# A change to a kernel

A Trainium2 kernel in raw Bass. Each change is traced through the code before it is run; then its result is given, and at the end why.

## The inputs

From the reference program:

~~~python
D_MODEL = 1024
BATCH = 1
SEQ = 512
DEPTH = 2
N_EVEN = (DEPTH + 1) // 2
N_ODD = DEPTH // 2
POOL_WINDOWS = (2, 4, 8, 16)
POOL_GROUPS = 4
POOL_WIDTH = D_MODEL // 2
POOL_GDIM = POOL_WIDTH // POOL_GROUPS
SGU_GROUPS = 4
SGU_WIDTH = D_MODEL // 2
SGU_GDIM = SGU_WIDTH // SGU_GROUPS
SGU_CHUNK = 128
EVEN_IN = POOL_WIDTH + 2 * SGU_WIDTH
EVEN_MIX = POOL_WIDTH + SGU_WIDTH
NSA_HEADS = 8
NSA_KV_GROUPS = 2
NSA_HPG = NSA_HEADS // NSA_KV_GROUPS
NSA_HEAD_DIM = 64
NSA_WIDTH = NSA_HEADS * NSA_HEAD_DIM
NSA_KV_WIDTH = NSA_KV_GROUPS * NSA_HEAD_DIM
CMP_BLOCK = 32
CMP_STRIDE = 16
CMP_HIDDEN = 128
SEL_BLOCK = 64
SEL_TOPK = 16
WINDOW = 512
Q_BLOCK = 128
FORCE_SCORE = 1.0e4
ROPE_THETA = 500000.0
ROPE_DIM = NSA_HEAD_DIM // 4
RET_HEADS = 4
RET_HEAD_DIM = 128
RET_WIDTH = RET_HEADS * RET_HEAD_DIM
RET_CHUNK = 128
RET_THETA = 10000.0
ODD_IN = NSA_WIDTH + 6 * NSA_KV_WIDTH + 3 * NSA_HEADS + 4 * RET_WIDTH
ODD_MIX = NSA_WIDTH + RET_WIDTH
NEG_INF = -1.0e30
SEG = 128
def setup_inputs(seed=0):
    out = dict(first_inputs(seed))
    for name, value in second_inputs(seed + 1).items():
        if name != "x":
            out[name + "_2"] = value
    return out
def setup_inputs(seed=0):
    import zlib
    import numpy as np
    out = dict(_drawn_inputs(seed))
    spreads = {}
    factors = {'ev_sgu_ln_b': 4.5,
     'od_cmp_k_pos': 8.0,
     'attn_norm_2': 3.878,
     'out_norm_dil_2': 5.611,
     'out_norm_fox_2': 5.974,
     'ffn_norm_2': 7.216,
     'b_router_group_2': 8.0,
     'b_router_expert_2': 8.0,
     'final_norm_2': 2.728}
    for name, (base, spread) in spreads.items():
        noise = np.random.default_rng([zlib.crc32(name.encode()), seed]).standard_normal(out[name].shape)
        drawn = base * np.exp(spread * noise) if base else spread * noise
        out[name] = __import__('jax').numpy.asarray(drawn.astype(out[name].dtype))
    for name, factor in factors.items():
        out[name] = (out[name] * factor).astype(out[name].dtype)
    return out
~~~

## The kernel

This version passes the check below. Parts that the changes do not touch are left out, as marked.

~~~python
import numpy as np
from contextlib import ExitStack
import concourse.bass as bass
from concourse import mybir
fp32 = mybir.dt.float32
fp32r = mybir.dt.float32r
bf16 = mybir.dt.bfloat16
i32 = mybir.dt.int32
ALU = mybir.AluOpType
ACT = mybir.ActivationFunctionType
AX = mybir.AxisListType
P = 128
D = 1024
T = 512
MT = T // P
KT = D // P
# ... lines 17 to 21 left out
DH = 64
NH = 8
# ... lines 24 to 35 left out
QC, KC_, VC_, KS_, VS_, KW_, VW_, GT_ = 0, 512, 640, 768, 896, 1024, 1152, 1280
RQ_, RK_, RV_, RG_ = 1304, 1816, 2328, 2840
QA_, KA_, VA_, QF_, KF_, VF_, FP_ = 0, 512, 1024, 1536, 2048, 2560, 3072
TW = 640
class Chain:
    def __init__(self, eng, sem, base=0):
        self.eng, self.sem, self.n = eng, sem, base
# ... lines 43 to 47 left out
def program(nc, a, out):
    h2_dram = nc.dram_tensor("h2_rows", [T, D], fp32).ap()
    slot_dram = nc.dram_tensor("expert_rows", [NB * HB, D], fp32).ap()
    bias_dram = nc.dram_tensor("distance_bias", [NH, TW], fp32).ap()
    ctx = ExitStack()
    with ctx:
        def sb(name, shape, dt=fp32):
            return ctx.enter_context(nc.sbuf_tensor(name, shape, dt))
        def sem(name):
            return ctx.enter_context(nc.semaphore(name))
# ... lines 58 to 61 left out
        OPS_R = nc.alloc_sbuf_tensor_at("OPS_R", [P, 2 * KT, T], fp32r, offset=OPS_AT)
# ... lines 63 to 65 left out
        HTH, HTL = OPS_R[:, 0:KT], OPS_R[:, KT:2 * KT]
        BIAS = OPS[:, KT:KT + NH]
        X = sb("X", [P, MT, D])
        Y = sb("Y", [P, MT, D])
        Z = sb("Z", [P, MT * OD])
        ST_AT = -(-nc.sbuf_base // 32) * 32
        sb("st_area", [P, 2112])
        ST = nc.alloc_sbuf_tensor_at("ST", [P, 2112], fp32, offset=ST_AT)
        ST_R = nc.alloc_sbuf_tensor_at("ST_R", [P, 2112], fp32r, offset=ST_AT)
        WK = sb("WK", [P, 3072])
# ... lines 76 to 78 left out
        SIL = WK[:, 0:1536].rearrange("p (s n) -> p s n", s=3)
        RAW = WK[:, 2048:3072].rearrange("p (s n) -> p s n", s=2)
        GP = sb("GP", [P, 2, D])
        STG = sb("STG", [P, 1056])
        ident = sb("ident", [P, P])
        ones = sb("ones", [P, P])
# ... lines 85 to 89 left out
        gains = sb("gains", [P, 7, KT])
        stat = sb("stat", [P, 64])
        PB = ctx.enter_context(nc.psum_tensor("PB", [P, 8, 512], fp32))
# ... lines 93 to 99 left out
        chunks = []
# ... lines 101 to 112 left out
        def split_chunk(eng, name, n, it=0):
# ... lines 114 to 121 left out
        def split_to(eng, name, n):
            for c in range(split_done[name], min(n, len(chunks))):
                if chunks[c]["words"]:
                    split_chunk(eng, name, c)
            split_done[name] = max(n, split_done[name])
        def wait_split(eng, n, it=0):
            eng.wait_ge(s_wlo, it * 3 + chunks[n]["splits"])
        def parts(n):
            o, w = (n % 3) * WR, chunks[n]["words"]
            return RING_R[:, o + HW:o + HW + w], RING_R[:, o:o + w]
        def product(o, x, w, start, stop):
            nc.tensor.matmul(o, x[0], w[0], start=start, stop=False)
            nc.tensor.matmul(o, x[0], w[1], start=False, stop=False)
            return nc.tensor.matmul(o, x[1], w[0], start=False, stop=stop)
# ... lines 136 to 142 left out
        class Sig:
            def __init__(self, name, total):
                if name not in shared:
                    shared[name] = [sem(name), 0]
                self.sem, self.base = shared[name]
                shared[name][1] += total
            def at(self, v):
                return self.sem, v + self.base
# ... lines 151 to 164 left out
            def squares(self, act, m):
                if self.src_by_tile:
                    act.wait_ge(self.ready[0][m], 16)
                else:
                    act.wait_ge(self.ready[0], self.ready[1](m))
                for i, (c0, c1) in enumerate(self.parts):
                    nc.scalar.activation(SIL[:, 0:2, :].rearrange("p a b -> p (a b)")[:, 0:c1 - c0],
                                         self.src[:, m, c0:c1], ACT.Square,
                                         accum_out=stat[:, 8 * i + m:8 * i + m + 1]).then_inc(self.sq.sem, 1)
                    act.wait_ge(*self.sq.at(m * len(self.parts) + i + 1))
                    nc.scalar.activation(stat[:, 16 + 8 * i + m:17 + 8 * i + m], stat[:, 8 * i + m:8 * i + m + 1],
                                         ACT.Sqrt, bias=stat[:, 60:61], scale=1.0 / (c1 - c0)).then_inc(self.stats.sem, 1)
# ... lines 177 to 189 left out
            def rows_scaled(self, dve, m):
                dve.wait_ge(*self.rec.at(m + 1))
                turned = lambda x: x.rearrange("q (p k) -> q p k", k=KT)
                nc.vector.scalar_tensor_tensor(Y[:, m, :].rearrange("q (k p) -> q p k", k=KT), turned(self.src[:, m, :]),
                                               stat[:, 32 + m:33 + m], turned(self.rows), ALU.mult, ALU.mult
                                               ).then_inc(self.xn.sem, 1)
            def reciprocals(self, dve, m):
                np_ = len(self.parts)
                for i in range(np_):
                    dve.wait_ge(*self.stats.at(m * np_ + i + 1))
                    nc.vector.reciprocal(stat[:, 32 + 8 * i + m:33 + 8 * i + m],
                                         stat[:, 16 + 8 * i + m:17 + 8 * i + m]).then_inc(self.rec.sem, 1)
# ... lines 202 to 339 left out
        class Down:
# ... lines 341 to 363 left out
                def chunk_ready(j):
                    wait_split(pe, self.n0 + j)
                    if self.ffn:
                        pe.wait_ge(*self.xlo.at(j + 1))
                    else:
                        for k in (2 * j, 2 * j + 1):
                            self.ready_k(pe, self.order[k])
                def tile(j, kk, m):
                    wh, wl = [x.rearrange("p (k n) -> p k n", n=D) for x in parts(self.n0 + j)]
                    n, k = 2 * j + kk, self.order[2 * j + kk]
                    for hf in range(2):
                        c, w = slice(m * P, (m + 1) * P), slice(hf * 512, (hf + 1) * 512)
                        t = product(PB[:, 2 * m + hf, :], (HTH[:, k % KT, c], HTL[:, k % KT, c]),
                                    (wh[:, kk, w], wl[:, kk, w]), start=(n == 0), stop=(n == self.nk - 1))
                    return t
# ... lines 379 to 430 left out
            def squares(self, act, m):
                act.wait_ge(*self.mm.at(m + 1))
                nc.scalar.activation(SIL[:, 0:2, :], PB[:, 2 * m:2 * m + 2, :], ACT.Square,
                                     accum_out=stat[:, m:m + 1]).then_inc(self.sq.sem, 1)
                act.wait_ge(*self.sq.at(m + 1))
                nc.scalar.activation(stat[:, 48 + m:49 + m], stat[:, m:m + 1], ACT.Sqrt,
                                     bias=stat[:, 60:61], scale=1.0 / D).then_inc(self.st.sem, 1)
            def added(self, dve, m):
# ... lines 439 to 488 left out
            def rows_act(self, act, norm):
                self.splits(act, "act")
                for m in range(MT):
                    norm.squares(act, m)
            def rows_dve(self, dve, norm):
# ... lines 494 to 515 left out
            def ready(self):
                return self.xr.sem, lambda m: self.xr.base + m + 1
# ... lines 518 to 558 left out
                def tile(it, k):
                    n, last = self.n0 + k, isinstance(it, int) and it * 3 + k == FT - 1
                    wait_split(pe, n, it)
                    pe.wait_ge(*self.hid.at(it * 3 + (k + 1)))
                    w = [x.rearrange("p (t k n) -> p t k n", t=2, k=KT) for x in parts(n)]
                    for t in range(2):
                        for kk in range(KT):
                            x = products(k, t, kk, w, slice(0, T))
                            if last and (t, kk) == (1, 1):
                                x.then_inc(self.rows01.sem, 1)
                        x.then_inc((self.gm if t == 0 else self.um).sem, 1)
# ... lines 570 to 573 left out
                def tile(it, k):
                    act.wait_ge(*self.gm.at(it * 3 + (k + 1)))
                    act.wait_ge(*self.hid.at(it * 3 + (k + 1)))
                    nc.scalar.activation(SIL[:, k, :], PB[:, BANK[k], :], ACT.Silu).then_inc(self.sl.sem, 1)
                    split_chunk(act, "act", self.n0 + k + 2, it)
# ... lines 579 to 584 left out
                def tile(it, k):
                    split_chunk(dve, "dve", self.n0 + k + 2, it)
                    if isinstance(it, int) and it * 3 + k == FT - 1:
                        down.split_hidden(dve, "dve", 0)
                    dve.wait_ge(*self.sl.at(it * 3 + (k + 1)))
                    dve.wait_ge(*self.um.at(it * 3 + (k + 1)))
                    nc.vector.tensor_tensor(Zt[:, bass.ds(it * 3 + k, 1), :].rearrange("p a t -> p (a t)"),
                                            PB[:, BANK[k] + 1, :], SIL[:, k, :], ALU.mult).then_inc(self.hid.sem, 1)
# ... lines 593 to 597 left out
        def wait_gain(eng, r):
            eng.wait_ge(s_gain[r % 2], 16 * (r // 2 + 1))
        def load_gain(eng, r):
            src = gain_rows[r].rearrange("(a n) -> a n", a=1).to_broadcast([P, D])
# ... lines 602 to 685 left out
        def even_act(act):
            act.wait_ge(e_bn, 2 * MT)
            nc.scalar.activation(stat[:, 40:44], bnag[:, :, 1], ACT.Sqrt, bias=stat[:, 61:62], scale=1.0).then_inc(e_sd.sem, 1)
            for g in range(4):
# ... lines 690 to 693 left out
                if g >= 1:
                    act.wait_ge(*e_pm.at(g))
                    nc.scalar.activation(mixed[:, g - 1, :], PB[:, 3 + (g - 1) % 2, :], ACT.Copy,
                                         scale=pscale[:, g - 1:g]).then_inc(e_ya.sem, 1)
# ... lines 698 to 809 left out
        def angles_dve(dve, ch):
            dve.wait_ge(s_od, 16 * 11)
            ang, kk, t1 = [SIL[:, i, 0:MT * 72] for i in range(3)]
# ... lines 813 to 1011 left out
        def cmp_turn(pe, i):
# ... lines 1013 to 1018 left out
            for g in range(2):
                for m in range(MT):
                    rows = Zo[:, m, base + g * DH:base + (g + 1) * DH]
# ... lines 1022 to 1025 left out
        def cmp_blocks(i):
            dve = nc.vector
            dve.wait_ge(s_od, 16 * 11)
            for g in range(2):
                dve.wait_ge(c_t, 2 * i + g + 1)
                src = PB[:, g, 1:T]
# ... lines 1032 to 1071 left out
            def at(*calls):
                def go(pe):
                    for f, x in calls:
                        f(pe, x)
                return go
# ... lines 1077 to 1151 left out
        NSA = [(c, i, r) for c in range(4) for i in range(MT) for r in range(2)]
        NU = len(NSA)
# ... lines 1154 to 1158 left out
        Pc = WK[:, 1024:2048].rearrange("p (a n) -> p a n", a=2)
        PTc = WK[:, 2048:3072].rearrange("p (a n) -> p a n", a=2)
# ... lines 1161 to 1167 left out
        a_s = Sig("attn_scores", NU)
        a_mx = Sig("attn_max", NU)
        a_ex = Sig("attn_exp", 2 * NU)
        a_t = Sig("attn_PT_mm", 2 * NU)
        a_pa = Sig("attn_PT_head0", NU)
# ... lines 1173 to 1180 stand in the diff
            def scores(u):
                c, i, r = NSA[u]
                w = width(u)
                if u >= 2:
                    pe.wait_ge(*a_ex.at(2 * u - 2))
                for a in range(2):
                    h = slice(a * DH, (a + 1) * DH)
# ... lines 1188 to 1192 left out
            def turned(u):
                for a in range(2):
                    pe.wait_ge(*normed_at(u, a))
                    for b in range(width(u) // P):
                        t = nc.tensor.transpose(PB[:, 4 + a, b * P:(b + 1) * P], PRn[u % 2][:, a, b * P:(b + 1) * P], ident[:])
                    t.then_inc(a_t.sem, 1)
# ... lines 1199 to 1205 left out
            def values(u):
# ... lines 1207 to 1213 left out
                nb = width(u) // P
                for b in range(nb):
                    for a in range(2):
                        v0 = (VS_, VW_)[r] + a * DH
# ... lines 1218 to 1270 left out
        def nsa_act(act):
            def exps(u):
# ... lines 1273 to 1275 left out
                for a in range(2):
                    nc.scalar.activation(PRn[u % 2][:, a, 0:width(u)], PB[:, 2 * (u % 2) + a, 0:width(u)], ACT.Exp,
                                         bias=nmax[:, u % 2, a:a + 1],
                                         accum_out=nden[:, u // 2 % 4, u % 2, a:a + 1]).then_inc(a_ex.sem, 1)
            exps(0)
            for u in range(NU):
                if u + 1 < NU:
                    exps(u + 1)
                if u == 1:
                    act.wait_ge(a_cr, 2)
                    nc.scalar.activation(WK[:, 1024:2048], WK[:, 1024:2048], ACT.Exp).then_inc(a_ce, 1)
                if u in CMP_AT:
                    act.wait_ge(a_cs, CMP_AT[u] + 2)
                    nc.scalar.activation(PTc[:, CMP_AT[u], :], PB[:, 7, :], ACT.Copy).then_inc(a_cp, 1)
# ... lines 1290 to 1295 left out
                if u in SPLIT_AT:
                    split_to(act, "act", d_od.n0 + SPLIT_AT[u])
                act.wait_ge(*a_t.at(2 * u + 1))
                w = width(u)
                nc.scalar.activation(PTn[u % 2][:, 0, 0:w], PB[:, 4, 0:w], ACT.Copy).then_inc(a_pa.sem, 1)
            act.wait_ge(*a_o.at(4))
            y_high(act, 3, 7)
        def nsa_dve(dve):
            def maxima(u):
                dve.wait_ge(*a_s.at(u + 1))
                b = 2 * (u % 2)
                nc.vector.tensor_reduce(nmax[:, u % 2, :], PB[:, b:b + 2, 0:width(u)], AX.X, ALU.max, negate=True).then_inc(a_mx.sem, 1)
            def normed(u):
                dve.wait_ge(*a_ex.at(2 * u + 2))
# ... lines 1310 to 1316 stand in the diff
            cs = PB[:, 4:6, :].rearrange("p a (j n) -> p a j n", n=NQ)
            nc.vector.tensor_reduce(cmax[:], cs, AX.X, ALU.max, negate=True).then_inc(a_cr, 1)
            dve.wait_ge(a_cr, 1)
            dve.wait_ge(*t_gn.at(RH))
            nc.vector.tensor_tensor(Pc.rearrange("p a (j n) -> p a j n", n=NQ), cs,
                                    cmax[:].unsqueeze(3).to_broadcast([P, 2, 16, NQ]), ALU.add).then_inc(a_cr, 1)
            for u in range(NU):
                normed(u)
                if u + 2 < NU:
                    maxima(u + 2)
                if u == 2:
                    dve.wait_ge(a_ce, 1)
                    nc.vector.tensor_reduce(cden[:], Pc.rearrange("p a (j n) -> p a j n", n=NQ), AX.X, ALU.add).then_inc(a_cr, 1)
                    dve.wait_ge(a_cr, 3)
                    nc.vector.reciprocal(cden[:], cden[:]).then_inc(a_cr, 1)
# ... lines 1332 to 1338 left out
                if u - 1 in SPLIT_AT:
                    split_to(dve, "dve", d_od.n0 + SPLIT_AT[u - 1])
                dve.wait_ge(*a_t.at(2 * u + 2))
                w = width(u)
                nc.vector.tensor_copy(PTn[u % 2][:, 1, 0:w], PB[:, 5, 0:w]).then_inc(a_pb.sem, 1)
            y_low(dve, 3, 7)
# ... lines 1345 to 1352 stand in the diff
            g = 12 * a + 3 * c + 1 + r
            return eng.tensor_scalar(p, p, nosc[:, u % 4, a:a + 1], gate_s[:, i, g:g + 1], ALU.mult, ALU.mult)
        def nsa_pool(pool):
# ... lines 1356 to 1363 stand in the diff
                    p = Pc[:, a, :].rearrange("p (j n) -> p j n", n=NQ)
                    nc.gpsimd.tensor_tensor(p, p, cden[:, a, :].unsqueeze(2).to_broadcast([P, 16, NQ]), ALU.mult).then_inc(a_cr, 1)
# ... lines 1366 to 1369 left out
        d_od = Down("od_out", KT, a["od_w_out"][0], 2, y_ready, order=Y_SEQ, ready_m=lambda eng, m: eng.wait_ge(*y_lo.at(KT)))
        n4 = Norm("n4", X, d_od.ready(), [(0, D)], gain=3)
        f1 = GateUp("ffn1", n4, a["ffn_w_gate"][1], a["ffn_w_up"][1])
        d_f1 = Down("ffn1_down", FT, a["ffn_w_down"][1], 3, ffn=f1)
        n5 = Norm("n5", X, d_f1.ready(), [(0, D)], gain=4)
        Z2 = Z[:, 0:MT * W2].rearrange("p (m n) -> p m n", m=MT)
        Z2 = Z[:, 0:MT * W2].rearrange("p (m n) -> p m n", m=MT)
        turned_in = lambda base: [Z2[:, m, base:base + 512] for m in range(MT)]
        qk_T = [WK[:, 0:2048].rearrange("p (c t) -> p c t", c=4), turned_in(KA_), turned_in(QA_), turned_in(KF_)]
        kdT, qdT, kfT, qfT = [[t[:, c, :] for c in range(4)] if i == 0 else t for i, t in enumerate(qk_T)]
        T_SETS = [(KA_, kdT, 1.0), (QA_, qdT, 0.125), (KF_, kfT, 1.0), (QF_, qfT, 0.125)]
        PR2 = ST[:, 0:2048].rearrange("p (s a n) -> p s a n", s=2, a=2)
        PT2 = turned_in(QF_)
        PT2 = [[PT2[2 * s + a].rearrange("p (k n) -> p k n", k=4) for a in range(2)] for s in range(2)]
        JUNK = WK[:, 2048:3072]
        rb = sb("rb", [NH * 4, NH])
        bfr = sb("bfr", [NH, 1])
# ... lines 1387 to 1390 left out
        g_dr = sem("forget_dram")
        g_ck = sem("forget_table")
# ... lines 1393 to 1396 left out
        q_mm2 = sem("two_T_mm")
        q_te = {"act": sem("two_T_act"), "dve": sem("two_T_dve")}
# ... lines 1399 to 1405 stand in the diff
        p_2 = Proj("in2", n5, a["w_in_2"][0], FP_, Z2, alt, order=[1, 0, 2, 4, 3, 5], banks=4)
        def forget_split_act():
            nc.scalar.wait_ge(s_2, 16 * 3)
            nc.scalar.wait_ge(b_dr, 16)
            nc.scalar.activation(fp_h, fp_raw, ACT.Copy).then_inc(g_w, 1)
# ... lines 1411 to 1413 left out
        def forget_pe(pe):
            pe.wait_ge(g_w, 2)
            turned_wait(pe, 2)
            wh, wl = [x.rearrange("p (k n) -> p k n", k=KT) for x in (fp_h, fp_l)]
# ... lines 1418 to 1423 left out
        def turn_pe(s):
            def go(pe):
                base = T_SETS[s][0]
                p_2.wait_cols(pe, (1, 2, 4, 5)[s])
# ... lines 1428 to 1436 left out
        def turn_take(s):
            def go(eng):
                base, dst, scale = T_SETS[s]
# ... lines 1440 to 1479 left out
        def bias_dve(dve):
            dve.wait_ge(b_mm, 1)
            for k, (c0, c1) in enumerate(((0, 512), (512, TW))):
                nc.vector.tensor_tensor(brow[:, c0:c1], PB[0:NH, 4 + k, 0:c1 - c0], badd[:, c0:c1], ALU.add).then_inc(b_sb, 1)
        bias_raw = [GP[:].rearrange("p s n -> p (s n)").rearrange("p (h t) -> p h t", h=4), Y[:, :, 512:1024]]
        def load_bias(pool, half):
            src = bass.AP(bias_dram.tensor, half * 4 * TW, [[1, P], [TW, 4], [1, T]])
            pool.dma_start(bias_raw[half], src).then_inc(b_ld, 16)
        TWO = [(f, c, i) for f in range(2) for c in range(4) for i in range(MT)]
        NU2 = len(TWO)
        Y2_AT = {24: 0, 26: 1, 27: 2, 29: 3}
        tmin = sb("two_min", [P, 2, 2])
        tden = sb("two_den", [P, 4, 2])
        t_qk = Sig("attn_scores", NU2)
        t_mx = Sig("attn_max", 2 * NU2)
        t_ex = Sig("attn_exp", 2 * NU2)
# ... lines 1496 to 1522 stand in the diff
                                         start=True, stop=(f == 0))
                if f == 1:
                    for a in range(2):
# ... lines 1526 to 1597 stand in the diff
                                         bias=tmin[:, u % 2, a:a + 1], scale=-1.0,
                                         accum_out=tden[:, u % 4, a:a + 1]).then_inc(t_ex.sem, 1)
            exps(0)
# ... lines 1601 to 1682 stand in the diff
        brt = Zr(36)
        strict = Zr(P)
# ... lines 1685 to 1885 left out
        def load_down(eng, s):
            for b in range(2):
                rows = slice((2 * pair_of[s] + b) * P, (2 * pair_of[s] + b + 1) * P)
                eng.dma_start(moe_d[s % 2][:, b].rearrange("p j n -> p (j n)"), w_rows[2][rows, :]
                              ).then_inc(m_wd[s % 2], 16)
        def moe_sync(sp):
            def load_gate_up(p):
                for b in range(2):
                    rows = slice((2 * p + b) * P, (2 * p + b + 1) * P)
# ... lines 1895 to 2071 left out
        def last_dve(dve):
# ... lines 2073 to 2080 left out
            def normed(m):
                dve.wait_ge(*l_st.at(m + 1))
                nc.vector.reciprocal(stat[:, 32 + m:33 + m], stat[:, 16 + m:17 + m]).then_inc(l_r.sem, 1)
                dve.wait_ge(*l_r.at(m + 1))
                nc.vector.scalar_tensor_tensor(Y[:, m, :], X[:, m, :], stat[:, 32 + m:33 + m], GP[:, 1, :],
                                               ALU.mult, ALU.mult).then_inc(l_y.sem, 1)
# ... lines 2087 to 2091 left out
        def last_act(act):
            nc.scalar.activation(stat[:, 62:63], stat[:, 60:61], ACT.Sqrt)
            for m in range(MT):
                act.wait_ge(*l_a.at(2 * (m + 1)))
                nc.scalar.activation(SIL[:, 0:2, :].rearrange("p a b -> p (a b)"), X[:, m, :], ACT.Square,
                                     accum_out=stat[:, m:m + 1]).then_inc(l_sq.sem, 1)
                act.wait_ge(*l_sq.at(m + 1))
                nc.scalar.activation(stat[:, 16 + m:17 + m], stat[:, m:m + 1], ACT.Sqrt, bias=stat[:, 60:61],
                                     scale=1.0 / D).then_inc(l_st.sem, 1)
# ... lines 2101 to 2104 left out
        def _(sp):
            sp.wait_ge(s_init, 1)
            sp.dma_start(ident[:], a["c_ident"]).then_inc(s_const, 16)
            x_v = a["x"][0].rearrange("(m p) n -> p m n", p=P)
            sp.dma_start(X[:, 0, :], x_v[:, 0, :]).then_inc(s_x[0], 16)
            load_chunk(sp, 0)
            sp.dma_start(X[:, 1, :], x_v[:, 1, :]).then_inc(s_x[1], 16)
            sp.dma_start(X[:, 2, :], x_v[:, 2, :]).then_inc(s_x[2], 16)
            sp.dma_start(X[:, 3, :], x_v[:, 3, :]).then_inc(s_x[3], 16)
            load_chunk(sp, 1)
            load_chunk(sp, 2)
# ... lines 2116 to 2121 stand in the diff
                sp.wait_ge(*l_y.at(m + 1))
                sp.dma_start(out_v[:, m, :], Y[:, m, :]).then_inc(s_out, 16)
            sp.wait_ge(s_out, 16 * MT)
        @block.gpsimd
        def _(pool):
            nc.gpsimd.memset(ones[:], 1.0).then_inc(s_init, 1)
            nc.gpsimd.memset(hidc[:], 0.0).then_inc(c_z, 1)
            nc.gpsimd.memset(zero_b[:], 0.0).then_inc(c_z, 1)
            nc.gpsimd.memset(stat[:, 60:61], 1e-6).then_inc(s_init, 1)
            nc.gpsimd.memset(stat[:, 61:62], 1e-5).then_inc(s_init, 1)
            for i, v in enumerate((a["ln_mix_pre"][0], a["ln_mix_pre"][1], a["ln_ffn_pre"][0], a["ln_ffn_pre"][1],
                                   a["attn_norm_2"][0])):
                pool.dma_start(gains[:, i, :], v.rearrange("(k p) -> p k", p=P), allow_slow_non_contiguous=True
# ... lines 2135 to 2159 left out
            for dst, src in ((bfr[:], a["b_forget_2"].rearrange("a h -> h a")), (rb[:], a["rel_bias_2"]),
                             (ST[:, 2048:2048 + KT * NH].rearrange("p (k n) -> p k n", k=KT),
                              a["w_in_2"][0].rearrange("(k p) n -> p k n", p=P)[:, :, FP_:FP_ + NH])):
                pool.dma_start(dst, src, allow_slow_non_contiguous=True).then_inc(s_2, 16)
            for dst, src in ((ohot, a["c_onehot"]), (badd, a["c_badd"].to_broadcast([NH, TW]))):
                pool.dma_start(dst, src, allow_slow_non_contiguous=True).then_inc(s_2b, 16)
# ... lines 2166 to 2170 left out
            pool.wait_ge(*d_f0.xr.at(MT))
# ... lines 2172 to 2182 left out
            pool.wait_ge(*d_f1.xr.at(MT))
            load_bias(pool, 0)
            pool.wait_ge(*n5.ready_tile(MT - 1))
            load_bias(pool, 1)
# ... lines 2187 to 2200 stand in the diff
                             (brt[:, 4:36], a["b_router_expert_2"].to_broadcast([P, NE])),
                             (strict, a["c_strict"]),
                             (Z[:, o_io:o_io + n_io], a["c_iotas"])):
                pool.dma_start(dst, src, allow_slow_non_contiguous=True).then_inc(s_rc, 16)
            moe_clear(pool)
            for m in range(MT):
                pool.wait_ge(*n6.xn.at(m + 1))
                pool.dma_start(h2_dram[m * P:(m + 1) * P, :], Y[:, m, :]).then_inc(s_h2, 16)
# ... lines 2209 to 2211 left out
        def _(act):
            act.wait_ge(s_init, 3)
            nc.scalar.activation(stat[:, 62:63], stat[:, 60:61], ACT.Sqrt).then_inc(s_init, 1)
# ... lines 2215 to 2223 left out
            n1.squares(act, 3)
            n1.scale(act, 3)
# ... lines 2226 to 2234 left out
            d_od.act(act, n4)
            f1.act(act)
# ... lines 2237 to 2243 stand in the diff
        @block.vector
        def _(dve):
            dve.wait_ge(s_const, 16)
            n1.reciprocals(dve, 0)
            dve.wait_ge(s_gain_n1, 16)
            n1.reciprocals(dve, 1)
            n1.evac(dve, 0)
            split_to(dve, "dve", 1)
            n1.low(dve, 0)
            n1.evac(dve, 1)
            n1.reciprocals(dve, 2)
            n1.low(dve, 1)
            n1.reciprocals(dve, 3)
            n1.evac(dve, 2)
            n1.low(dve, 2)
            n1.evac(dve, 3)
# ... lines 2260 to 2268 left out
            d_od.dve(dve, n4)
            f1.dve(dve, d_f1)
# ... lines 2271 to 2277 stand in the diff
        @block.tensor
        def _(pe):
            pe.wait_ge(s_init, 3)
            pe.wait_ge(s_const, 16)
            n1.turn(pe, 0)
            n1.turn(pe, 1)
            p_ev.pe(pe, {(0, 0, 1): lambda pe: n1.turn(pe, 2), (0, 0, 2): lambda pe: n1.turn(pe, 3)})
# ... lines 2285 to 2291 left out
            d_od.pe(pe, n4)
            f1.pe(pe, d_od)
# ... lines 2294 to 2300 stand in the diff
    f = np.float32
    p, c = np.arange(P)[:, None], np.arange(P)[None, :]
# ... lines 2303 to 2349 left out
~~~

## The check

Each version is built for the chip and then run in the instruction-level simulator with its race detector on. The run must end, and the outputs must be finite and agree with the reference within bounds. A version can fail by a data race, a semaphore race, a deadlock, NaN or inf, wrong values, a read of memory that it has not written, or a refusal by the build. The simulator fills memory that was never written with NaN and refuses most reads of bytes that still belong to an earlier tile.

## Change 1, to the kernel above

~~~diff
--- before.py
+++ after.py
@@ -1173,8 +1173,8 @@
         a_pb = Sig("attn_PT_head1", NU)
         a_o = Sig("attn_out_mm", 4)
         a_r = Sig("attn_scale", NU)
-        a_n0 = sem("attn_rows_head0")
-        a_n1 = sem("attn_rows_head1")
+        a_n0 = Sig("attn_rows_head0", NU // 2)
+        a_n1 = Sig("attn_rows_head1", NU + NU // 2)
         def width(u):
             return (NSA[u][1] + 1) * P
         def nsa_pe(pe):
@@ -1310,7 +1310,7 @@
                 nc.vector.reciprocal(nosc[:, u % 4, 0:2], nden[:, u // 2 % 4, u % 2, :]).then_inc(a_r.sem, 1)
                 dve.wait_ge(*a_r.at(u + 1))
                 if width(u) > 2 * P:
-                    rows_scaled(nc.vector, u, 0).then_inc(a_n0, 1)
+                    rows_scaled(nc.vector, u, 0).then_inc(a_n0.sem, 1)
             maxima(0)
             maxima(1)
             dve.wait_ge(a_cs, 1)
@@ -1345,8 +1345,8 @@
         def normed_at(u, a):
             wide = sum(width(v) > 2 * P for v in range(u + 1))
             if a == 0 and width(u) > 2 * P:
-                return a_n0, wide
-            return a_n1, 2 * (u + 1) - wide - (1 if a == 0 else 0)
+                return a_n0.at(wide)
+            return a_n1.at(2 * (u + 1) - wide - (1 if a == 0 else 0))
         def rows_scaled(eng, u, a):
             c, i, r = NSA[u]
             p = PRn[u % 2][:, a, 0:width(u)]
@@ -1356,8 +1356,8 @@
             for u in range(NU):
                 pool.wait_ge(*a_r.at(u + 1))
                 if width(u) <= 2 * P:
-                    rows_scaled(nc.gpsimd, u, 0).then_inc(a_n1, 1)
-                rows_scaled(nc.gpsimd, u, 1).then_inc(a_n1, 1)
+                    rows_scaled(nc.gpsimd, u, 0).then_inc(a_n1.sem, 1)
+                rows_scaled(nc.gpsimd, u, 1).then_inc(a_n1.sem, 1)
                 if u in (2, 4):
                     a = u // 2 - 1
                     pool.wait_ge(a_cr, 5)
@@ -1399,7 +1399,7 @@
         lfT, ltT = STG[0:NH, 0:512], STG[0:NH, 512:1024]
         leT, lzT = JUNK[0:NH, 0:512], JUNK[0:NH, 512:1024]
         c_dram = nc.dram_tensor("forget_sums", [NH, T], fp32).ap()
-        CK = HTL.bitcast(fp32)
+        CK = [Y[:, h % 4, h // 4 * 512:h // 4 * 512 + 512] for h in range(NH)]
         g_w = sem("forget_weights_split")
         fp_raw = ST[:, 2048:2048 + KT * NH]
         fp_h, fp_l = ST_R[:, 0:KT * NH], ST_R[:, 2048:2048 + KT * NH]
@@ -1496,27 +1496,51 @@
         t_tr = Sig("attn_PT_mm", 2 * NU2)
         t_pa = Sig("attn_PT_head0", NU2)
         t_pb = Sig("attn_PT_head1", NU2)
-        t_pv = Sig("attn_out_mm", NU2)
+        t_out = Sig("attn_out_mm", 8)
         t_iv = Sig("attn_scale", NU2)
-        t_oe = Sig("attn_out", NU2)
+        t_n0 = Sig("attn_rows_head0", NU2 // 2)
+        t_n1 = Sig("attn_rows_head1", NU2 + NU2 // 2)
         t_sq = Sig("norm_square", 2 * MT)
         t_st = Sig("norm_stats", 2)
         t_rs = Sig("norm_rstd", 2)
-        t_yn = {"dil": sem("two_dil_normed"), "act": sem("two_fox_normed_act"), "dve": sem("two_fox_normed_dve")}
-        t_ym = Sig("attn_yT_mm", KT)
+        t_acc = sem("two_squares_added")
+        t_ss = sem("two_squares_mm")
+        t_sc = sem("two_squares_taken")
+        t_half = sem("two_dil_out_mm")
+        t_hx = sem("two_dil_out_added")
         t_yh = Sig("attn_y_high", KT)
         t_yl = Sig("attn_y_low", KT)
+        ACC = [JUNK[:, 0:512], WK[:, 0:512]]
+        SQ = JUNK[:, 512:1024]
+        SUMS_AT = 22
         def width2(u):
             return (TWO[u][2] + 1) * P
-        def turn_y2(k, bank):
+        def normed2_at(u, a):
+            wide = sum(width2(v) > 2 * P for v in range(u + 1))
+            if a == 0 and width2(u) > 2 * P:
+                return t_n0.at(wide)
+            return t_n1.at(2 * (u + 1) - wide - (1 if a == 0 else 0))
+        def rows2_scaled(eng, u, a):
+            p = PR2[:, u % 2, a, 0:width2(u)]
+            return eng.tensor_scalar(p, p, tden[:, u % 4, a:a + 1], None, ALU.mult)
+        def sums_pe(pe, f, o):
+            pe.wait_ge(t_acc, 3 * (f + 1))
             for m in range(MT):
-                t = nc.tensor.transpose(PB[:, bank, m * P:(m + 1) * P], Y[:, m, k * P:(k + 1) * P], ident[:])
-            t.then_inc(t_ym.sem, 1)
+                t = nc.tensor.matmul(o[:, m:m + 1], ACC[f][:, m * P:(m + 1) * P], ones[:, 0:1], start=True, stop=True)
+            t.then_inc(t_ss, 1)
+        def sums_dve(dve, f, o):
+            dve.wait_ge(t_ss, f + 1)
+            nc.vector.tensor_copy(stat[:, 8 + 4 * f:12 + 4 * f], o).then_inc(t_sc, 1)
+        DIL_SUMS, FOX_SUMS = PB[:, 0, 508:512], PB[:, 6, 0:4]
         def two_pe(pe):
             def scores(u):
                 f, c, i = TWO[u]
                 w = width2(u)
                 q, k = ((qdT, kdT), (qfT, kfT))[f]
+                if u >= 2:
+                    pe.wait_ge(*t_ex.at(2 * u - 2))
+                if u == SUMS_AT + 2:
+                    sums_pe(pe, 0, DIL_SUMS)
                 for a in range(2):
                     h = slice(a * DH, (a + 1) * DH)
                     t = nc.tensor.matmul(PB[:, 2 * (u % 2) + a, 0:w], q[c][h, i * P:(i + 1) * P], k[c][h, 0:w],
@@ -1526,72 +1550,63 @@
                         t = nc.tensor.matmul(PB[:, 2 * (u % 2) + a, i * P:w], ident_b[:], causal_b[:], start=False, stop=True)
                 t.then_inc(t_qk.sem, 1)
             def turned(u):
-                pe.wait_ge(*t_ex.at(2 * u + 2))
-                if u:
-                    pe.wait_ge(*t_pa.at(u))
-                    pe.wait_ge(*t_pb.at(u))
                 for a in range(2):
+                    pe.wait_ge(*normed2_at(u, a))
                     for b in range(width2(u) // P):
                         t = nc.tensor.transpose(PB[:, 4 + a, b * P:(b + 1) * P], PR2[:, u % 2, a, b * P:(b + 1) * P], ident[:])
                     t.then_inc(t_tr.sem, 1)
             def values(u):
                 f, c, i = TWO[u]
-                if u:
-                    pe.wait_ge(*t_oe.at(u))
+                n = 4 * f + c
+                if i == 0 and n >= 2:
+                    pe.wait_ge(*t_yl.at(n - 1))
+                    pe.wait_ge(*t_sq.at(n - 1))
                 pe.wait_ge(*t_pa.at(u + 1))
                 pe.wait_ge(*t_pb.at(u + 1))
                 v0 = (VA_, VF_)[f] + c * P
                 nb = width2(u) // P
-                for a in range(2):
-                    for b in range(nb):
-                        t = nc.tensor.matmul(PB[:, 6, a * DH:(a + 1) * DH], PT2[u % 2][a][:, b, :],
-                                             Z2[:, b, v0 + a * DH:v0 + (a + 1) * DH], start=(b == 0), stop=(b == nb - 1))
-                t.then_inc(t_pv.sem, 1)
+                for b in range(nb):
+                    for a in range(2):
+                        t = nc.tensor.matmul(PB[a * DH:(a + 1) * DH, 6 + n % 2, i * P:(i + 1) * P],
+                                             Z2[:, b, v0 + a * DH:v0 + (a + 1) * DH], PT2[u % 2][a][:, b, :],
+                                             start=(b == 0), stop=(b == nb - 1))
+                if i == MT - 1:
+                    t.then_inc(t_out.sem, 1)
             p_2.wait_all(pe)
             turned_wait(pe, 4)
             scores(0)
             scores(1)
             for u in range(NU2):
-                turned(u)
                 if u + 2 < NU2:
                     scores(u + 2)
                 if u >= 1:
                     values(u - 1)
-                if u in Y2_AT:
-                    k = Y2_AT[u]
-                    pe.wait_ge(t_yn["dil"], MT)
-                    if k:
-                        pe.wait_ge(*t_yl.at(k))
-                    turn_y2(k, 7)
+                turned(u)
             values(NU2 - 1)
-        def two_last_pe(pe):
-            pe.wait_ge(t_yn["act"], 2)
-            pe.wait_ge(t_yn["dve"], 2)
-            for k in range(4, KT):
-                turn_y2(k, k)
-        def y2_high(act, k, bank):
-            act.wait_ge(*t_ym.at(k + 1))
-            nc.scalar.activation(HTH[:, k, :], PB[:, bank, :], ACT.Copy, scale=gains[:, 5, k:k + 1]).then_inc(t_yh.sem, 1)
-        def y2_low(dve, k, bank):
+        def y2_high(act, k):
+            act.wait_ge(*t_out.at(k + 1))
+            nc.scalar.activation(HTH[:, k, :], PB[:, 6 + k % 2, :], ACT.Copy, scale=gains[:, 5, k:k + 1]).then_inc(t_yh.sem, 1)
+        def y2_low(dve, k):
             dve.wait_ge(*t_yh.at(k + 1))
-            nc.vector.scalar_tensor_tensor(HTL[:, k, :], PB[:, bank, :], gains[:, 5, k:k + 1], HTH[:, k, :].bitcast(fp32),
+            nc.vector.scalar_tensor_tensor(HTL[:, k, :], PB[:, 6 + k % 2, :], gains[:, 5, k:k + 1], HTH[:, k, :].bitcast(fp32),
                                            ALU.mult, ALU.subtract).then_inc(t_yl.sem, 1)
-        def square2(act, half, m):
-            n = MT * half + m
-            if n >= 2:
-                act.wait_ge(*t_sq.at(n - 1))
-            nc.scalar.activation(JUNK[:, n % 2 * 512:n % 2 * 512 + 512], Y[:, m, half * 512:(half + 1) * 512], ACT.Square,
-                                 accum_out=stat[:, 4 * half + m:4 * half + m + 1]).then_inc(t_sq.sem, 1)
+        def square2(act, k):
+            f, c = k // 4, k % 4
+            if k:
+                act.wait_ge(t_acc, 3 * f + max(c - 1, 0))
+            nc.scalar.activation(SQ if c else ACC[f], PB[:, 6 + k % 2, :], ACT.Square).then_inc(t_sq.sem, 1)
         def root2(act, half):
-            act.wait_ge(*t_sq.at(MT * (half + 1)))
-            nc.scalar.activation(stat[:, 16 + 4 * half:20 + 4 * half], stat[:, 4 * half:4 * half + 4], ACT.Sqrt,
+            act.wait_ge(t_sc, half + 1)
+            nc.scalar.activation(stat[:, 24 + 4 * half:28 + 4 * half], stat[:, 8 + 4 * half:12 + 4 * half], ACT.Sqrt,
                                  bias=stat[:, 60:61], scale=1.0 / 512).then_inc(t_st.sem, 1)
         def rstd2(dve, half):
             dve.wait_ge(*t_st.at(half + 1))
-            nc.vector.reciprocal(stat[:, 32 + 4 * half:36 + 4 * half], stat[:, 16 + 4 * half:20 + 4 * half]).then_inc(t_rs.sem, 1)
+            nc.vector.reciprocal(stat[:, 40 + 4 * half:44 + 4 * half], stat[:, 24 + 4 * half:28 + 4 * half]).then_inc(t_rs.sem, 1)
         def two_act(act):
             def exps(u):
                 act.wait_ge(*t_mx.at(2 * u + 2))
+                if u >= 2:
+                    act.wait_ge(*t_tr.at(2 * u - 2))
                 w = width2(u)
                 for a in range(2):
                     nc.scalar.activation(PR2[:, u % 2, a, 0:w], PB[:, 2 * (u % 2) + a, 0:w], ACT.Exp,
@@ -1601,82 +1616,158 @@
             for u in range(NU2):
                 if u + 1 < NU2:
                     exps(u + 1)
+                if u >= 5 and u % 4 == 1:
+                    y2_high(act, u // 4 - 1)
+                    square2(act, u // 4 - 1)
+                if u == SUMS_AT + 1:
+                    split_to(act, "act", d_2.n0 + 3)
                 act.wait_ge(*t_tr.at(2 * u + 1))
                 w = width2(u)
                 nc.scalar.activation(PT2[u % 2][0][:, 0:w // P, :].rearrange("p k n -> p (k n)"), PB[:, 4, 0:w], ACT.Copy
                                      ).then_inc(t_pa.sem, 1)
-                if 17 <= u < 21:
-                    act.wait_ge(*t_oe.at(NU2 // 2))
-                    square2(act, 0, u - 17)
-                if u == 21:
-                    root2(act, 0)
-                if u - 1 in Y2_AT:
-                    y2_high(act, Y2_AT[u - 1], 7)
-            for m in range(MT):
-                act.wait_ge(*t_oe.at(NU2 - MT + m + 1))
-                square2(act, 1, m)
+            y2_high(act, KT - 1)
+            square2(act, KT - 1)
+            root2(act, 0)
             root2(act, 1)
-            act.wait_ge(*t_rs.at(2))
-            for m in range(2):
-                nc.scalar.activation(Y[:, m, 512:1024], Y[:, m, 512:1024], ACT.Copy, scale=stat[:, 36 + m:37 + m]
-                                     ).then_inc(t_yn["act"], 1)
-            for k in range(4, KT):
-                y2_high(act, k, k)
         def two_dve(dve):
             def maxima(u):
                 f, c, i = TWO[u]
                 w = width2(u)
                 dve.wait_ge(*t_qk.at(u + 1))
+                if u == SUMS_AT + 2:
+                    sums_dve(dve, 0, DIL_SUMS)
                 for a in range(2):
                     h = 2 * c + a
-                    table = CK[:, h, 0:w] if f else bias_raw[h // 4][:, h % 4, w - 1::-1]
+                    table = CK[h][:, 0:w] if f else bias_raw[h // 4][:, h % 4, w - 1::-1]
                     s = PB[:, 2 * (u % 2) + a, 0:w]
                     nc.vector.tensor_tensor_reduce(s, s, table, -1.0, 3.0e38, ALU.add, ALU.min, tmin[:, u % 2, a:a + 1]
                                                    ).then_inc(t_mx.sem, 1)
-            def inverse(u):
+            def normed(u):
+                dve.wait_ge(*t_ex.at(2 * u + 2))
                 nc.vector.reciprocal(tden[:, u % 4, :], tden[:, u % 4, :]).then_inc(t_iv.sem, 1)
-            def scaled(u):
-                f, c, i = TWO[u]
-                dve.wait_ge(*t_iv.at(u + 1))
-                dve.wait_ge(*t_pv.at(u + 1))
-                y = Y[:, i, f * 512 + c * P:f * 512 + (c + 1) * P]
-                nc.vector.tensor_tensor(y.rearrange("p (a d) -> p a d", a=2), PB[:, 6, 0:P].rearrange("p (a d) -> p a d", a=2),
-                                        tden[:, u % 4, :].unsqueeze(2).to_broadcast([P, 2, DH]), ALU.mult).then_inc(t_oe.sem, 1)
+                if width2(u) > 2 * P:
+                    dve.wait_ge(*t_iv.at(u + 1))
+                    rows2_scaled(nc.vector, u, 0).then_inc(t_n0.sem, 1)
             dve.wait_ge(b_ld, 32)
             maxima(0)
             maxima(1)
             for u in range(NU2):
+                normed(u)
+                if u + 2 in (16, 24):
+                    dve.wait_ge(g_ck, 16 * (u // 8))
+                if u + 2 < NU2:
+                    maxima(u + 2)
+                if u >= 6 and u % 4 == 2:
+                    y2_low(dve, u // 4 - 1)
+                if u == SUMS_AT + 2:
+                    split_to(dve, "dve", d_2.n0 + 3)
                 dve.wait_ge(*t_tr.at(2 * u + 2))
                 w = width2(u)
                 nc.vector.tensor_copy(PT2[u % 2][1][:, 0:w // P, :].rearrange("p k n -> p (k n)"), PB[:, 5, 0:w]).then_inc(t_pb.sem, 1)
-                if u + 2 == NU2 // 2:
-                    dve.wait_ge(g_ck, 16)
-                if u + 2 < NU2:
-                    maxima(u + 2)
-                dve.wait_ge(*t_ex.at(2 * u + 2))
-                inverse(u)
-                if u:
-                    scaled(u - 1)
-                if u == 22:
-                    rstd2(dve, 0)
-                if u - 1 in Y2_AT:
-                    y2_low(dve, Y2_AT[u - 1], 7)
-            scaled(NU2 - 1)
+            y2_low(dve, KT - 1)
+            rstd2(dve, 0)
+            sums_dve(dve, 1, FOX_SUMS)
             rstd2(dve, 1)
-            dve.wait_ge(*t_rs.at(2))
-            for m in range(2, MT):
-                nc.vector.tensor_scalar(Y[:, m, 512:1024], Y[:, m, 512:1024], stat[:, 36 + m:37 + m], None, ALU.mult
-                                        ).then_inc(t_yn["dve"], 1)
-            for k in range(4, KT):
-                y2_low(dve, k, k)
         def two_pool(pool):
-            pool.wait_ge(*t_rs.at(1))
+            def added(k):
+                f, c = k // 4, k % 4
+                if c:
+                    pool.wait_ge(*t_sq.at(k + 1))
+                    if c >= 2:
+                        pool.wait_ge(t_acc, 3 * f + c - 1)
+                    nc.gpsimd.tensor_tensor(ACC[f], ACC[f], SQ, ALU.add).then_inc(t_acc, 1)
+            for u in range(NU2):
+                pool.wait_ge(*t_iv.at(u + 1))
+                if width2(u) <= 2 * P:
+                    rows2_scaled(nc.gpsimd, u, 0).then_inc(t_n1.sem, 1)
+                rows2_scaled(nc.gpsimd, u, 1).then_inc(t_n1.sem, 1)
+                if u >= 6 and u % 4 == 2:
+                    added(u // 4 - 1)
+            added(KT - 1)
+        def load_sums(sp, half):
+            if half == 0:
+                sp.wait_ge(g_dr, 16)
+            else:
+                sp.wait_ge(*t_mx.at(NU2))
+            src = bass.AP(c_dram.tensor, half * 4 * T, [[0, P], [T, 4], [1, T]])
+            sp.dma_start(Y[:, :, half * 512:(half + 1) * 512], src).then_inc(g_ck, 16)
+        d_2 = Down("out2", KT, a["w_out_2"][0], None, lambda eng, k: eng.wait_ge(*t_yl.at(k + 1)))
+        n6 = Norm("n6", X, d_2.ready(), [(0, D)], rows=GP[:, 0, :], split=False)
+        def out2_pe(pe):
+            def tile(j, m, start, stop):
+                wh, wl = [x.rearrange("p (k n) -> p k n", n=D) for x in parts(d_2.n0 + j)]
+                for kk in range(2):
+                    k, c = 2 * j + kk, slice(m * P, (m + 1) * P)
+                    for hf in range(2):
+                        w = slice(hf * 512, (hf + 1) * 512)
+                        t = product(PB[:, 2 * m + hf, :], (HTH[:, k, c], HTL[:, k, c]), (wh[:, kk, w], wl[:, kk, w]),
+                                    start=(start and kk == 0), stop=(stop and kk == 1))
+                return t
+            def chunk_ready(j):
+                wait_split(pe, d_2.n0 + j)
+                pe.wait_ge(*t_yl.at(2 * j + 2))
+            for j in range(2):
+                chunk_ready(j)
+                for m in range(MT):
+                    if (j, m) == (0, 2):
+                        pe.wait_ge(*t_yl.at(KT))
+                        sums_pe(pe, 1, FOX_SUMS)
+                    if (j, m) == (0, 3):
+                        pe.wait_ge(t_sc, 2)
+                    t = tile(j, m, j == 0, j == 1)
+                    if j == 1:
+                        t.then_inc(t_half, 1)
+                if j == 0:
+                    t.then_inc(d_2.free.sem, 1)
             for m in range(MT):
-                nc.gpsimd.tensor_scalar(Y[:, m, 0:512], Y[:, m, 0:512], stat[:, 32 + m:33 + m], None, ALU.mult
-                                        ).then_inc(t_yn["dil"], 1)
-        d_2 = Down("out2", KT, a["w_out_2"][0], None, lambda eng, k: eng.wait_ge(*t_yl.at(k + 1)),
-                   ready_m=lambda eng, m: eng.wait_ge(*t_yl.at(2 * m + 2)))
-        n6 = Norm("n6", X, d_2.ready(), [(0, D)], rows=GP[:, 0, :], split=False)
+                pe.wait_ge(t_hx, m + 1)
+                for j in (2, 3):
+                    if m == 0:
+                        chunk_ready(j)
+                    if m == MT - 1:
+                        n6.turn(pe, j - 2)
+                    t = tile(j, m, j == 2, j == 3)
+                t.then_inc(d_2.mm.sem, 1)
+        def out2_act(act):
+            split_to(act, "act", d_2.n0 + 4)
+            for m in range(MT):
+                n6.squares(act, m)
+        def out2_dve(dve):
+            def half(f, m):
+                src = PB[:, 2 * m:2 * m + 2, :].rearrange("p a b -> p (a b)")
+                return nc.vector.scalar_tensor_tensor(X[:, m, :], src, stat[:, 40 + 4 * f + m:41 + 4 * f + m], X[:, m, :],
+                                                      ALU.mult, ALU.add)
+            def dil_added(m):
+                dve.wait_ge(t_half, m + 1)
+                dve.wait_ge(*t_rs.at(1))
+                half(0, m).then_inc(t_hx, 1)
+            def added(m):
+                dve.wait_ge(*d_2.mm.at(m + 1))
+                dve.wait_ge(*t_rs.at(2))
+                dve.wait_ge(t_hx, m + 1)
+                half(1, m).then_inc(d_2.xr.sem, 1)
+            dil_added(0)
+            dil_added(1)
+            dil_added(2)
+            split_to(dve, "dve", d_2.n0 + 4)
+            dil_added(3)
+            wait_gain(dve, 4)
+            added(0)
+            n6.reciprocals(dve, 0)
+            n6.rows_scaled(dve, 0)
+            added(1)
+            n6.reciprocals(dve, 1)
+            n6.rows_scaled(dve, 1)
+            added(2)
+            n6.evac(dve, 0)
+            n6.reciprocals(dve, 2)
+            n6.rows_scaled(dve, 2)
+            n6.evac(dve, 1)
+            added(3)
+            n6.evac(dve, 2)
+            n6.reciprocals(dve, 3)
+            n6.rows_scaled(dve, 3)
+            n6.evac(dve, 3)
         o_ = [0]
         Zr = lambda words: (Z[:, o_[0]:o_[0] + words], o_.__setitem__(0, o_[0] + words))[0]
         wrt = Zr(KT * 36).rearrange("p (k n) -> p k n", k=KT)
@@ -2116,6 +2207,9 @@
             for n in range(3, len(chunks)):
                 if n == d_od.n0 + 3:
                     moe_fill(sp)
+                if n == d_2.n0 + 3:
+                    load_sums(sp, 0)
+                    load_sums(sp, 1)
                 load_chunk(sp, n)
             moe_sync(sp)
             for m in range(MT):
@@ -2187,14 +2281,10 @@
             nc.gpsimd.memset(lzT, 0.0).then_inc(g_z, 1)
             pool.wait_ge(g_ch, 5)
             pool.dma_start(c_dram[:, :], ltT).then_inc(g_dr, 16)
-            pool.wait_ge(g_dr, 16)
-            pool.wait_ge(*p_2.mm.at((MT + 1) * len(p_2.cols)))
-            pool.dma_start(CK.rearrange("p h t -> p (h t)"), bass.AP(c_dram.tensor, 0, [[0, P], [1, NH * T]])).then_inc(g_ck, 16)
-            pool.wait_ge(*t_mx.at(NU2))
+            two_pool(pool)
             load_gain(pool, 4)
             load_gain(pool, 5)
-            two_pool(pool)
-            pool.wait_ge(*t_pv.at(NU2))
+            pool.wait_ge(*t_out.at(KT))
             for dst, src in ((wrt[:, :, 0:4], a["w_router_group_2"][0].rearrange("(p k) n -> p k n", p=P)),
                              (wrt[:, :, 4:36], a["w_router_expert_2"][0].rearrange("(p k) n -> p k n", p=P)),
                              (brt[:, 0:4], a["b_router_group_2"].to_broadcast([P, 4])),
@@ -2237,7 +2327,7 @@
             d_f1.act(act, n5)
             p_2.take(act, "act", {0: forget_split_act, 3: forget_act}, {1: turn_take(0), 2: turn_take(1), 4: turn_take(2), 5: turn_take(3)})
             two_act(act)
-            d_2.rows_act(act, n6)
+            out2_act(act)
             router_act(act)
             moe_act(act)
             last_act(act)
@@ -2271,7 +2361,7 @@
             d_f1.dve(dve, n5)
             p_2.take(dve, "dve", {0: forget_split_dve, 3: forget_dve}, {1: turn_take(0), 2: turn_take(1), 4: turn_take(2), 5: turn_take(3)})
             two_dve(dve)
-            d_2.rows_dve(dve, n6)
+            out2_dve(dve)
             router_dve(dve)
             moe_dve(dve)
             last_dve(dve)
@@ -2294,7 +2384,7 @@
             d_f1.pe(pe, n5)
             p_2.pe(pe, {**d_f1.turns(n5), (1, 1): turn_pe(0), (2, 1): turn_pe(1), (3, 1): forget_pe, (4, 1): turn_pe(2), (5, 1): turn_pe(3)})
             two_pe(pe)
-            d_2.pe(pe, n6, two_last_pe)
+            out2_pe(pe)
             router_pe(pe)
             moe_pe(pe)
 def shape_constants():
~~~

### Trace

1. Hunks in order.
 - `a_n0`, `a_n1` become `Sig`s of NU//2 and NU+NU//2, with all their uses.
 - `CK` moves from `HTL` to eight [P, 512] pieces of `Y`.
 - Signals are renamed. `ACC`, `SQ` are laid in `WK`. Softmax rows are scaled before the transpose. Values go to banks 6 and 7 transposed, and squares are summed through PE into banks 0 and 6.
 - ACT, DVE and Pool loops are rewritten. `load_sums` and `out2_*` are added.
 - SP calls `load_sums` twice before chunk `d_2.n0 + 3`. Pool loses its CK DMA and three waits. The four engines call `out2_*`.

2. Does either shared row signal miscount? NU = 32, and `width(u) > 2 * P` holds for i = 2, 3. At u = 31, `wide` = 16, so a_n0 reaches 16 = NU//2, and a_n1 reaches 64 - 16 = 48 = NU + NU//2. The t_n0 and t_n1 totals agree in the same way. DVE alone increments the first and Pool alone the second. The bases match.

3. Are the score banks and `PR2` slots reused too early? `scores(u)` waits `t_ex.at(2 * u - 2)`. For u = 2 that is 2, both exps of u = 0. For u = 31 it is 60, both exps of u = 29. `exps(u)` waits `t_tr.at(2 * u - 2)`: at u = 2 both heads of u = 0 have been transposed. `tmin[u % 2]` is rewritten by `maxima(u+2)` after `normed(u)` waited `t_ex.at(2 * u + 2)`. `tden[u % 4]` is rewritten by `exps(u+4)` after the transposes of u+2, which waited for Pool's scaling of u+2, issued behind that of u. These reuses are ordered.

4. Banks 4 and 5: `turned(u)` has lost its own t_pa and t_pb waits, but `values(u - 1)` now precedes it and waits `t_pa.at(u)` and `t_pb.at(u)`. For u = 1 these are 1 and 1. `PT2[u % 2]` is refilled after t_tr of u, which PE issues behind `values(u-2)`; the Trainium skill's TensorE page states that matmuls complete in program order. Closed.

5. Banks 6 and 7: for n = 2, `values(8)` waits `t_yl.at(1)` and `t_sq.at(1)`. ACT runs `y2_high(0)` and `square2(0)` at u = 5, DVE `y2_low(0)` at u = 6, and PE needs them at its trip 9. For n = 7, `values(28)` needs t_yl 6, made at DVE u = 26. No cycle arises. `y2_low(k)` waits only for `t_yh`, so its read of bank 6+k%2 can overlap ACT's `square2(k)` read of that bank. Both are reads. The skill's PSUM page counts read against read as a collision on silicon, so this place remains a secondary doubt.

6. `ACC` and `SQ`: square2(1) waits t_acc 0, square2(2) 1, square2(3) 2, square2(4) 3, square2(5) 3, square2(6) 4, square2(7) 5. Pool makes 1, 2, 3 for k = 1 to 3 and 4, 5, 6 for k = 5 to 7. Each write of `SQ` follows the add that consumed the previous one. `ACC[1]` lies over `kdT[0]`, but square2(4) waits t_out 5, which is behind all first-form scores. The Pool operands are all SBUF. Ordered.

7. Sums: `scores(24)` follows `exps(22)` on bank 0 and writes cols 0:128, since TWO[24] is (1, 2, 0). The sums use cols 508:512. The clearing of bits by `start=True` leaves data intact, and each sum is one matmul. DVE copies them in `maxima(24)` before its t_mx increments, so scores(26) comes later. t_acc 3 is made by Pool at u = 18, ahead of PE trip 22. Fox sums in bank 6 wait for t_yl 8 and t_acc 6, and tile (0, 3) waits t_sc 2. Closed.

8. `out2`: banks 2m and 2m+1 restart at j = 2 after `t_hx` m+1. The stat columns 8:16, 24:32, 40:48 do not meet n6's 0:4, 16:20, 32:36. DVE splits chunk n0+3 after `dil_added(2)`, for which PE needs only the first half, and `free` after j = 0 lets the loader run. Uses of `free` by other loaders and the banks of `n6.turn` stand in left-out lines. The scale by rstd after the product equals scaling rows before it, and root2, rstd2 keep the 1/512 factor.

9. `CK` bytes: half 0 fills `Y[:, :, 0:512]` after `g_dr` 16, which Pool reaches behind `n5.ready_tile(MT - 1)` and the forget sums. Half 1 overwrites `bias_raw[1]` after `t_mx.at(NU2)`, value 32, hence after maxima(15). Heads 4 to 7 are first read at u = 24. Bytes are placed correctly.

10. Is the `g_ck` count sound? Both DMAs use `.then_inc(g_ck, 16)`. SP issues half 0, waits t_mx 32, and issues half 1; it never waits for half 0 to land. DVE completes maxima(15) at trip u = 13, releasing half 1. At u = 14 it runs `dve.wait_ge(g_ck, 16 * (u // 8))`, which is 16, and maxima(16) reads `CK[0]`. So half 1 is released before DVE's wait for 16, and both DMAs may be in flight when that wait is evaluated.

11. Does the queue order save it? The skill's DMA page says completion on an issuing engine is not FIFO, and warns that two in-flight DMAs on one semaphore let the later one's partial increments fill the earlier count. Half 0 at 12 plus half 1 at 4 would satisfy 16. No edge runs from half 0's completion to half 1's issue: t_mx 32 comes from f = 0 work, which reads no CK. The later wait for 32 at u = 22 demands both and is sound; the wait for 16 is not. In ordinary timing half 0 lands many units earlier, so the values would likely be right, but the ordering is absent from the code.

12. Weighing: the slot, PSUM and accumulator reuses close by their waits. The shared-bank reads of step 5 are a lesser possibility. The wait for 16 on `g_ck` can be met by increments of two unordered DMAs on any schedule the detector considers. The forecast is a semaphore race at that wait.

Verdict before the run: it fails with a semaphore race (chance of passing: 27 in 100).

### Result

The version failed with a data race.

~~~text
PsumBankConflict: PSUM bank conflict (core 0): DVE READ(PB) and the earlier Activation READ(PB) both use PSUM bank 6, partitions 0-31, and nothing orders them: the earlier instruction is Activation instruction #524 and engine DVE is only synchronized with Activation instructions through #523.
Prior Instruction I-2156 : ACT Activation out=[dt.float32@WK_set+2048:[[3072, 128], [1, 512]]] in=[dt.float32@PB_set+3072:[[4096, 128], [1, 512]], 0, 1, 0] func=ActivationFunctionType.Square  update:S[norm_square]++1
Current Instruction I-3780 : DVE TensorScalarPtr wait:S[attn_y_high]>=9 out=[dt.float32r@OPS_R_50_set+4096:[[8192, 128], [1, 512]]] in=[dt.float32@PB_set+3072:[[4096, 128], [1, 512]], dt.float32@gains_set+40:[[56, 128], [1, 1]], dt.float32@OPS_R_50_set:[[8192, 128], [1, 512]]] op0=AluOpType.mult reverse0=False op1=AluOpType.subtract reverse1=False apply_transpose=False is_tensor_scalar_addr=False is_scalar_tensor_tensor=True is_tensor_tensor_scan=False negate_second_output=False  update:S[attn_y_low]++1
~~~

## Trying a fix

Step 5 names it: #524 is `square2(0)`, #523 `y2_high(0)`. DVE's `y2_low(0)`, waiting `attn_y_high` 9, shares bank 6 with #524; it must wait for `t_sq`. Steps 10 and 11 name a separate race: SP needs `g_ck` 16 before half 1.

~~~diff
--- before.py
+++ after.py
@@ -1589,4 +1589,5 @@
         def y2_low(dve, k):
             dve.wait_ge(*t_yh.at(k + 1))
+            dve.wait_ge(*t_sq.at(k + 1))
             nc.vector.scalar_tensor_tensor(HTL[:, k, :], PB[:, 6 + k % 2, :], gains[:, 5, k:k + 1], HTH[:, k, :].bitcast(fp32),
                                            ALU.mult, ALU.subtract).then_inc(t_yl.sem, 1)
@@ -1690,4 +1691,5 @@
             else:
                 sp.wait_ge(*t_mx.at(NU2))
+                sp.wait_ge(g_ck, 16)
             src = bass.AP(c_dram.tensor, half * 4 * T, [[0, P], [T, 4], [1, T]])
             sp.dma_start(Y[:, :, half * 512:(half + 1) * 512], src).then_inc(g_ck, 16)
~~~

ACT issues `square2(k)` at trip 4k+5 and DVE reaches `y2_low(k)` at 4k+6; the Pool adds behind its `t_acc` wait come from earlier trips, so no cycle arises. The wait on `g_ck` orders half 1's increments after those counted for 16. The run stopped at k = 0, so the fox half, the bank reuse in `out2_pe` and left-out turns remain unproven. Chance of passing: 77 in 100.

The patched version deadlocked.

~~~text
DeadlockException: Deadlock detected!
simulate(): machine quiescent with 55 timeline(s) still parked — deadlock:
  core 0 I-10815: parked on DeviceAcquire { device: Engine { engine: PE, component: WAIT_STAGE }, role: OTHER, parts: DeviceParts { mask: 65535, mode: 0 } }
  core 0 I-10815: parked on SemWait { wait: SyncWait { sync_type: semaphore, id: 223, ant_name: Some("expert_gate_up_w0"), wait_mode: sem_ge_imm, wait_value: Some(64), wait_reg: None }, receive_overhead_ns: 29 }
  core 0 I-10816: parked on DeviceAcquire { device: Engine { engine: PE, component: WAIT_STAGE }, role: OTHER, parts: DeviceParts { mask: 65535, mode: 0 } }
  core 0 I-10817: parked on DeviceAcquire { device: Engine { engine: PE, component: WAIT_STAGE }, role: OTHER, parts: DeviceParts { mask: 65535, mode: 0 } }
[cut]
~~~

### A second try, on top of the first

The first fault is gone: no bank conflict is reported, and a deadlock that it hid shows. The message, cut after three PE entries, has I-10815 waiting for `expert_gate_up_w0` 64. `moe_sync` on SP holds `load_gate_up`, so SP has likely stopped there, behind the chunk loop; its own wait is not printed. In `out2_pe` only `if j == 0` increments `d_2.free.sem`. Chunk 1 ends on instructions that carry `t_half`, and chunks 2 and 3 signal only `d_2.mm`, so the count stays 1 where `d_2.pe` likely gave one per freed chunk. The expert weights likely reuse the ring and wait for these counts. This repair signals chunk 1, and chunk 2, on matmuls behind their last uses that carry no increment: the last of tile (2, 0) and of tile (2, 3).

~~~diff
--- before.py
+++ after.py
@@ -1730,4 +1730,6 @@
                         n6.turn(pe, j - 2)
                     t = tile(j, m, j == 2, j == 3)
+                    if j == 2 and m in (0, MT - 1):
+                        t.then_inc(d_2.free.sem, 1)
                 t.then_inc(d_2.mm.sem, 1)
         def out2_act(act):
~~~

Matmuls complete in program order, so `free` reaches 2 behind every read of chunk 1 and 3 behind every read of chunk 2, while `mm` still closes chunk 3. The count expected by the left-out lines is not visible: a wait for 4, or on another signal, would still deadlock. Races in the expert part may also have been hidden. That leaves the odds near even. Chance of passing: 57 in 100.

The patched version passed the check.

The run confirms the three hunks together, not on a chip. The first two were never run apart; the third is all that separates the deadlocked version from the one that passed. They cure the printed faults; `y2_low(k)` gives up its overlap with `square2(k)`, SP its early half 1. The ring diagnosis guessed at left-out lines, and which of the two added `free` counts was needed is unproven. Try 2's "three PE entries" are four, for three instructions; its "chunks 2 and 3 signal only `d_2.mm`" is false of chunk 2: its matmuls carried no increment, and `d_2.mm` sits on the last matmul of chunk 3.

## Why change 1 failed

The Trainium skill's PSUM page decides the first fault: two engines on one bank and quadrant must be ordered, reads against reads included. Before the change `square2` read `Y` in SBUF, so no ACT read of the bank came between `y2_high` and `y2_low`, and `t_yh` sufficed.

The second fault falls under another rule: a wait for a count is met only if the instructions that the program still issues supply it. The change replaced `d_2.pe` by `out2_pe`, which raised `free` once. The last two versions differ only in two more increments of `free`, so a wait on that semaphore lacked a count. That wait stands in left-out lines, and whether it needed the second count, the third or both is not shown.

A chip can be harmed by the first fault. The page reports ScalarE-read with VectorE-read collisions as error 1004, with wrong data mostly returned to the readers. Whether the two reads overlap in time here is not run.

The trace in hindsight. Step 5 found the pair and cited the right rule, yet called it only "a secondary doubt". Step 12 kept it as "a lesser possibility" and gave no reason for ranking it below the `g_ck` count. The first `y2_low`, at u = 6, comes well before the `g_ck` wait at u = 14.

Steps 10 and 11 counted `g_ck` correctly. Half 1's increments were ordered neither after DVE's wait for 16 nor after half 0's increments, so they raced. The checker's verdict on this is not run: the first run stopped earlier, and both later ones had SP wait for 16 before half 1. The patched version keeps that wait.

Step 8 said that "`free` after j = 0 lets the loader run" and left the other uses of `free` open as left-out lines. It did not ask which signal reports the end of j = 1, where only `t_half` is incremented, or of j = 2. The deadlock and its repair make this gap the likely second fault.

Step 1 says that the four engines call `out2_*`. The diff has three such calls, `out2_act`, `out2_dve` and `out2_pe`; Pool calls none. This does not bear on the faults.

To carry over. When a change gives a PSUM bank a new read or write, check that it is ordered with every instruction of another engine on the same bank and quadrant, reads included. A wait on the first of two adjacent ACT reads does not cover the second. When a loop is rewritten, also check that each count that a remaining wait needs is still supplied.
